# GLA head loop: new order for the decay factors, the output-gate eviction, the key transposes and the mean-square matmul on ScalarE, VectorE and TensorE

A Trainium2 kernel in raw Bass, reviewed for correctness before it was run.

## The reference

~~~python
import jax, jax.numpy as jnp
from jax import lax
import numpy as np
import math
D_MODEL = 1024
BATCH = 1
SEQ = 512
DEPTH = 1
GLA_HEADS = 4
GLA_KEY_DIM = D_MODEL // 2
GLA_VALUE_DIM = D_MODEL
GLA_HEAD_K = GLA_KEY_DIM // GLA_HEADS
GLA_HEAD_V = GLA_VALUE_DIM // GLA_HEADS
GATE_RANK = 16
GATE_NORMALIZER = 16.0
CHUNK = 64
POOL_GROUPS = 4
POOL_WIDTH = D_MODEL // 2
POOL_GROUP_W = POOL_WIDTH // POOL_GROUPS
POOL_OUT_GROUP_W = D_MODEL // POOL_GROUPS
POOL_WINDOWS = (2, 4, 8, 16)
N_BRANCHES = 2
D_FF = -(-8 * D_MODEL // (3 * 256)) * 256
IN_WIDTH = 2 * GLA_KEY_DIM + 2 * GLA_VALUE_DIM + 2 * GATE_RANK + POOL_WIDTH + N_BRANCHES * D_MODEL
EPS = 1e-6
def rmsnorm(x, g):
    xf = x.astype(jnp.float32)
    y = xf * lax.rsqrt(jnp.mean(xf * xf, axis=-1, keepdims=True) + EPS)
    return (y * g.astype(jnp.float32)).astype(x.dtype)
def gla_chunked(q, k, v, log_a, include_diag):
    bsz, heads, length, dk = q.shape
    dv = v.shape[-1]
    n = length // CHUNK
    q = q.reshape(bsz, heads, n, CHUNK, dk).astype(jnp.float32)
    k = k.reshape(bsz, heads, n, CHUNK, dk).astype(jnp.float32)
    v = v.reshape(bsz, heads, n, CHUNK, dv).astype(jnp.float32)
    b = jnp.cumsum(log_a.reshape(bsz, heads, n, CHUNK, dk).astype(jnp.float32), axis=3)
    b_last = b[:, :, :, -1:, :]
    q_e = q * jnp.exp(b)
    k_e = k * jnp.exp(-b)
    k_d = k * jnp.exp(b_last - b)
    mask = jnp.tril(jnp.ones((CHUNK, CHUNK), dtype=bool), 0 if include_diag else -1)
    scores = jnp.einsum('bhncd,bhnsd->bhncs', q_e, k_e)
    scores = jnp.where(mask, scores, 0.0)
    o_intra = jnp.einsum('bhncs,bhnse->bhnce', scores, v)
    kv = jnp.einsum('bhnsd,bhnse->bhnde', k_d, v)
    decay = jnp.exp(b_last[:, :, :, 0, :])
    def step(state, inp):
        kv_n, dec_n = inp
        return dec_n[..., None] * state + kv_n, state
    s0 = jnp.zeros((bsz, heads, dk, dv), jnp.float32)
    _, s_in = lax.scan(step, s0, (jnp.moveaxis(kv, 2, 0), jnp.moveaxis(decay, 2, 0)))
    s_in = jnp.moveaxis(s_in, 0, 2)
    o_inter = jnp.einsum('bhncd,bhnde->bhnce', q_e, s_in)
    return (o_intra + o_inter).reshape(bsz, heads, length, dv)
def to_heads(t, heads):
    bsz, length, width = t.shape
    return t.reshape(bsz, length, heads, width // heads).transpose(0, 2, 1, 3)
def multiscale_pool(u):
    bsz, length, _ = u.shape
    ug = u.reshape(bsz, length, POOL_GROUPS, POOL_GROUP_W).astype(jnp.float32)
    cs = jnp.concatenate([jnp.zeros((bsz, 1, POOL_GROUPS, POOL_GROUP_W), jnp.float32),
                          jnp.cumsum(ug, axis=1)], axis=1)
    pos = jnp.arange(length)[:, None]
    win = jnp.array(POOL_WINDOWS, dtype=jnp.int32)[None, :]
    lo = jnp.clip(pos - win // 2, 0, length)
    hi = jnp.clip(pos + win - win // 2, 0, length)
    gi = jnp.arange(POOL_GROUPS)[None, :]
    window_sum = cs[:, hi, gi] - cs[:, lo, gi]
    count = (hi - lo).astype(jnp.float32)[None, :, :, None]
    return window_sum / count - ug
def first_inputs(seed: int = 0) -> dict:
    key = jax.random.key(seed)
    ks = jax.random.split(key, 16)
    def nrm(k, shape, scale):
        return jax.random.normal(k, shape, jnp.float32) * scale
    return {
        'x': nrm(ks[0], (BATCH, SEQ, D_MODEL), 1.0),
        'norm_mix': 1.0 + nrm(ks[1], (DEPTH, D_MODEL), 0.05),
        'w_in': nrm(ks[2], (DEPTH, D_MODEL, IN_WIDTH), D_MODEL ** -0.5),
        'w_decay_up_fwd': nrm(ks[3], (DEPTH, GATE_RANK, GLA_KEY_DIM), GATE_RANK ** -0.5),
        'b_decay_fwd': nrm(ks[4], (DEPTH, GLA_KEY_DIM), 0.1),
        'w_decay_up_bwd': nrm(ks[5], (DEPTH, GATE_RANK, GLA_KEY_DIM), GATE_RANK ** -0.5),
        'b_decay_bwd': nrm(ks[6], (DEPTH, GLA_KEY_DIM), 0.1),
        'gla_norm': 1.0 + nrm(ks[7], (DEPTH, GLA_VALUE_DIM), 0.05),
        'w_branch_gla': nrm(ks[8], (DEPTH, GLA_VALUE_DIM, D_MODEL), GLA_VALUE_DIM ** -0.5),
        'w_pool_group': nrm(ks[9], (DEPTH, POOL_GROUPS, POOL_GROUP_W, POOL_OUT_GROUP_W), POOL_GROUP_W ** -0.5),
        'pool_scale': 1.0 + nrm(ks[10], (DEPTH, D_MODEL), 0.05),
        'w_out': nrm(ks[11], (DEPTH, D_MODEL, D_MODEL), D_MODEL ** -0.5),
        'norm_ffn': 1.0 + nrm(ks[12], (DEPTH, D_MODEL), 0.05),
        'w_ffn_in': nrm(ks[13], (DEPTH, D_MODEL, 2 * D_FF), D_MODEL ** -0.5),
        'w_ffn_out': nrm(ks[14], (DEPTH, D_FF, D_MODEL), D_FF ** -0.5),
        'norm_final': 1.0 + nrm(ks[15], (D_MODEL,), 0.05),
    }
def first_block(x, norm_mix, w_in, w_decay_up_fwd, b_decay_fwd, w_decay_up_bwd, b_decay_bwd,
              gla_norm, w_branch_gla, w_pool_group, pool_scale, w_out, norm_ffn,
              w_ffn_in, w_ffn_out, norm_final):
    bsz, length, _ = x.shape
    split_sizes = [GLA_KEY_DIM, GLA_KEY_DIM, GLA_VALUE_DIM, GLA_VALUE_DIM, GATE_RANK, GATE_RANK,
                   POOL_WIDTH, D_MODEL, D_MODEL]
    split_points = [int(p) for p in np.cumsum(split_sizes)[:-1]]
    for l in range(DEPTH):
        h = rmsnorm(x, norm_mix[l])
        proj = h @ w_in[l]
        q, k, v, r, lr_f, lr_b, u, g_a, g_b = jnp.split(proj, split_points, axis=-1)
        log_a_f = jax.nn.log_sigmoid((lr_f @ w_decay_up_fwd[l] + b_decay_fwd[l]).astype(jnp.float32)) / GATE_NORMALIZER
        log_a_b = jax.nn.log_sigmoid((lr_b @ w_decay_up_bwd[l] + b_decay_bwd[l]).astype(jnp.float32)) / GATE_NORMALIZER
        qh = to_heads(q, GLA_HEADS) * (GLA_HEAD_K ** -0.5)
        kh = to_heads(k, GLA_HEADS)
        vh = to_heads(v, GLA_HEADS)
        af = to_heads(log_a_f, GLA_HEADS)
        ab = to_heads(log_a_b, GLA_HEADS)
        o_fwd = gla_chunked(qh, kh, vh, af, include_diag=True)
        o_bwd = jnp.flip(gla_chunked(jnp.flip(qh, 2), jnp.flip(kh, 2), jnp.flip(vh, 2), jnp.flip(ab, 2),
                                     include_diag=False), 2)
        o = o_fwd + o_bwd
        o = o * lax.rsqrt(jnp.mean(o * o, axis=-1, keepdims=True) + EPS)
        o = o.transpose(0, 2, 1, 3).reshape(bsz, length, GLA_VALUE_DIM) * gla_norm[l].astype(jnp.float32)
        o = (o * jax.nn.silu(r.astype(jnp.float32))).astype(x.dtype)
        y_a = o @ w_branch_gla[l]
        pooled = multiscale_pool(u)
        y_b = jnp.einsum('blgc,gcd->blgd', pooled, w_pool_group[l]).reshape(bsz, length, D_MODEL)
        y_b = (y_b * pool_scale[l]).astype(x.dtype)
        merged = jax.nn.sigmoid(g_a) * y_a + jax.nn.sigmoid(g_b) * y_b
        x = x + merged @ w_out[l]
        h2 = rmsnorm(x, norm_ffn[l])
        gate, up = jnp.split(h2 @ w_ffn_in[l], 2, axis=-1)
        x = x + (jax.nn.silu(gate) * up) @ w_ffn_out[l]
    return rmsnorm(x, norm_final)
ATTN_HEADS = 8
ATTN_HEAD_DIM = 64
ATTN_WIDTH = ATTN_HEADS * ATTN_HEAD_DIM
DILATED_PATTERNS = ((128, 1), (512, 4), (2048, 16))
ATTN_BLOCK = 128
N_BUCKETS = 32
MAX_DISTANCE = 2048
NEG_INF = -1e30
HGRN_HEADS = 8
HGRN_KEY_DIM = 128
HGRN_VAL_DIM = 128
HGRN_FDIM = HGRN_HEADS * HGRN_KEY_DIM
HGRN_WIDTH = HGRN_HEADS * HGRN_VAL_DIM
HGRN_CHUNK = 64
IN_WIDTH_2 = 4 * ATTN_WIDTH + 2 * HGRN_FDIM + 2 * HGRN_WIDTH + 2 * D_MODEL
def rmsnorm_2(x, g):
    xf = x.astype(jnp.float32)
    y = xf * lax.rsqrt(jnp.mean(xf * xf, axis=-1, keepdims=True) + EPS)
    return (y * g.astype(jnp.float32)).astype(x.dtype)
def t5_bucket(dist):
    max_exact = N_BUCKETS // 2
    n = dist.astype(jnp.float32)
    large = max_exact + (jnp.log(jnp.maximum(n, 1.0) / max_exact)
                         / math.log(MAX_DISTANCE / max_exact)
                         * (N_BUCKETS - max_exact)).astype(jnp.int32)
    large = jnp.minimum(large, N_BUCKETS - 1)
    return jnp.where(dist < max_exact, dist, large)
def dilated_pattern(q, k, v, rel_bias, window, dilation):
    B, S, H, E = q.shape
    L = S // dilation
    span = window // dilation
    nb = -(-L // ATTN_BLOCK)
    Lp = nb * ATTN_BLOCK
    def to_sub(t):
        t = t.reshape(B, L, dilation, H, E).transpose(0, 2, 3, 1, 4)
        return jnp.pad(t, ((0, 0), (0, 0), (0, 0), (0, Lp - L), (0, 0)))
    def kv_blocks(t):
        tp = jnp.pad(to_sub(t), ((0, 0), (0, 0), (0, 0), (ATTN_BLOCK, 0), (0, 0)))
        prev = tp[:, :, :, :Lp].reshape(B, dilation, H, nb, ATTN_BLOCK, E)
        cur = tp[:, :, :, ATTN_BLOCK:].reshape(B, dilation, H, nb, ATTN_BLOCK, E)
        return jnp.concatenate([prev, cur], axis=4)
    qs = to_sub(q).reshape(B, dilation, H, nb, ATTN_BLOCK, E)
    ks, vs = kv_blocks(k), kv_blocks(v)
    qi = jnp.arange(ATTN_BLOCK)[:, None]
    kj = jnp.arange(2 * ATTN_BLOCK)[None, :]
    delta = qi + ATTN_BLOCK - kj
    band = (delta >= 0) & (delta <= span)
    key_pos = jnp.arange(nb)[:, None, None] * ATTN_BLOCK + kj[None] - ATTN_BLOCK
    mask = band[None] & (key_pos >= 0)
    bucket = t5_bucket(jnp.clip(delta, 0, None) * dilation)
    bias = rel_bias.astype(jnp.float32)[bucket].transpose(2, 0, 1)
    s = jnp.einsum('bdhnqe,bdhnke->bdhnqk', qs, ks) * (E ** -0.5) + bias[None, None, :, None]
    s = jnp.where(mask, s, NEG_INF)
    m = jnp.max(s, axis=-1, keepdims=True)
    p = jnp.exp(s - m)
    den = jnp.sum(p, axis=-1, keepdims=True)
    o = jnp.einsum('bdhnqk,bdhnke->bdhnqe', p, vs) / den
    lse = (m + jnp.log(den))[..., 0]
    o = o.reshape(B, dilation, H, Lp, E)[:, :, :, :L].transpose(0, 3, 1, 2, 4).reshape(B, S, H, E)
    lse = lse.reshape(B, dilation, H, Lp)[..., :L].transpose(0, 3, 1, 2).reshape(B, S, H)
    return o, lse
def dilated_attention(q, k, v, rel_bias):
    outs, lses = [], []
    for window, dilation in DILATED_PATTERNS:
        o, lse = dilated_pattern(q, k, v, rel_bias, window, dilation)
        outs.append(o)
        lses.append(lse)
    w = jax.nn.softmax(jnp.stack(lses, 0), axis=0)
    return jnp.einsum('gbsh,gbshe->bshe', w, jnp.stack(outs, 0))
def hgrn2_recurrence(q, f_raw, i, lb):
    B, S, H, DK = q.shape
    DV = i.shape[-1]
    C = HGRN_CHUNK
    nc = S // C
    f = lb + (1.0 - lb) * jax.nn.sigmoid(f_raw)
    g = jnp.log(f)
    k = 1.0 - f
    def chunks(t):
        return t.reshape(B, nc, C, H, t.shape[-1]).transpose(1, 0, 3, 2, 4)
    causal = jnp.tril(jnp.ones((C, C), dtype=bool))
    def step(state, inp):
        qc, kc, vc, gc = inp
        b = jnp.cumsum(gc, axis=2)
        o_inter = jnp.einsum('bhtk,bhkv->bhtv', qc * jnp.exp(b), state)
        diff = b[:, :, :, None, :] - b[:, :, None, :, :]
        decay = jnp.exp(jnp.where(causal[:, :, None], diff, -jnp.inf))
        a = jnp.einsum('bhtk,bhsk,bhtsk->bhts', qc, kc, decay)
        o_intra = jnp.einsum('bhts,bhsv->bhtv', a, vc)
        b_last = b[:, :, -1:, :]
        new_state = (jnp.exp(b_last[:, :, 0, :])[..., None] * state
                     + jnp.einsum('bhsk,bhsv->bhkv', kc * jnp.exp(b_last - b), vc))
        return new_state, o_inter + o_intra
    s0 = jnp.zeros((B, H, DK, DV), jnp.float32)
    _, o = lax.scan(step, s0, (chunks(q), chunks(k), chunks(i), chunks(g)))
    return o.transpose(1, 0, 3, 2, 4).reshape(B, S, H, DV)
def second_inputs(seed: int = 0) -> dict:
    key = jax.random.key(seed)
    ks = jax.random.split(key, 13)
    D = D_MODEL
    nrm = lambda k, shape, fan_in: jax.random.normal(k, shape, jnp.float32) * fan_in ** -0.5
    return {
        "x": jax.random.normal(ks[0], (BATCH, SEQ, D), jnp.float32),
        "c": jax.random.normal(ks[1], (BATCH, D), jnp.float32),
        "w_ada": nrm(ks[2], (DEPTH, D, 3 * D), D),
        "b_ada": 0.02 * jax.random.normal(ks[3], (DEPTH, 3 * D), jnp.float32),
        "norm_g": 1.0 + 0.05 * jax.random.normal(ks[4], (DEPTH, D), jnp.float32),
        "w_in": nrm(ks[5], (DEPTH, D, IN_WIDTH_2), D),
        "hgrn_onorm_g": 1.0 + 0.05 * jax.random.normal(ks[6], (DEPTH, HGRN_VAL_DIM), jnp.float32),
        "w_branch_a": nrm(ks[7], (DEPTH, ATTN_WIDTH, D), ATTN_WIDTH),
        "w_branch_b": nrm(ks[8], (DEPTH, HGRN_WIDTH, D), HGRN_WIDTH),
        "w_out": nrm(ks[9], (DEPTH, D, D), D),
        "rel_bias": 0.5 * jax.random.normal(ks[10], (N_BUCKETS, ATTN_HEADS), jnp.float32),
        "hgrn_lb": 0.5 * jax.random.normal(ks[11], (DEPTH + 1, HGRN_FDIM), jnp.float32),
        "final_g": 1.0 + 0.05 * jax.random.normal(ks[12], (D,), jnp.float32),
    }
def second_block(x, c, w_ada, b_ada, norm_g, w_in, hgrn_onorm_g, w_branch_a, w_branch_b,
              w_out, rel_bias, hgrn_lb, final_g):
    B, S, D = x.shape
    sizes = [ATTN_WIDTH] * 4 + [HGRN_FDIM, HGRN_FDIM, HGRN_WIDTH, HGRN_WIDTH, D_MODEL, D_MODEL]
    cuts = [int(v) for v in np.cumsum(sizes)[:-1]]
    lower_bounds = jnp.cumsum(jax.nn.softmax(hgrn_lb.astype(jnp.float32), axis=0), axis=0)
    for l in range(DEPTH):
        mod = jax.nn.silu(c) @ w_ada[l] + b_ada[l]
        shift, scale, gate = jnp.split(mod, 3, axis=-1)
        h = rmsnorm_2(x, norm_g[l]) * (1.0 + scale[:, None]) + shift[:, None]
        proj = h @ w_in[l]
        q_a, k_a, v_a, z_a, q_b, f_b, i_b, z_b, g_a, g_b = jnp.split(proj, cuts, axis=-1)
        heads_a = lambda t: t.astype(jnp.float32).reshape(B, S, ATTN_HEADS, ATTN_HEAD_DIM)
        o_a = dilated_attention(heads_a(q_a), heads_a(k_a), heads_a(v_a), rel_bias)
        o_a = o_a.reshape(B, S, ATTN_WIDTH).astype(x.dtype) * jax.nn.silu(z_a)
        heads_b = lambda t, e: t.astype(jnp.float32).reshape(B, S, HGRN_HEADS, e)
        lb = lower_bounds[l].reshape(HGRN_HEADS, HGRN_KEY_DIM)
        o_b = hgrn2_recurrence(jax.nn.silu(heads_b(q_b, HGRN_KEY_DIM)), heads_b(f_b, HGRN_KEY_DIM),
                               heads_b(i_b, HGRN_VAL_DIM), lb)
        o_b = rmsnorm_2(o_b, hgrn_onorm_g[l]).reshape(B, S, HGRN_WIDTH).astype(x.dtype) * jax.nn.silu(z_b)
        y = jax.nn.sigmoid(g_a) * (o_a @ w_branch_a[l]) + jax.nn.sigmoid(g_b) * (o_b @ w_branch_b[l])
        x = x + gate[:, None] * (y @ w_out[l])
    return rmsnorm_2(x, final_g)
def setup_inputs(seed=0):
    out = dict(first_inputs(seed))
    for name, value in second_inputs(seed + 1).items():
        if name != "x":
            out[name + "_2"] = value
    return out
def reference(
    x, norm_mix, w_in, w_decay_up_fwd, b_decay_fwd, w_decay_up_bwd, b_decay_bwd, gla_norm,
    w_branch_gla, w_pool_group, pool_scale, w_out, norm_ffn, w_ffn_in, w_ffn_out, norm_final,
    c_2, w_ada_2, b_ada_2, norm_g_2, w_in_2, hgrn_onorm_g_2, w_branch_a_2, w_branch_b_2,
    w_out_2, rel_bias_2, hgrn_lb_2, final_g_2,
):
    x = first_block(
        x, norm_mix, w_in, w_decay_up_fwd, b_decay_fwd, w_decay_up_bwd, b_decay_bwd, gla_norm,
        w_branch_gla, w_pool_group, pool_scale, w_out, norm_ffn, w_ffn_in, w_ffn_out,
        norm_final,
    )
    return second_block(
        x, c_2, w_ada_2, b_ada_2, norm_g_2, w_in_2, hgrn_onorm_g_2, w_branch_a_2, w_branch_b_2,
        w_out_2, rel_bias_2, hgrn_lb_2, final_g_2,
    )
_drawn_inputs = setup_inputs
def setup_inputs(seed=0):
    import zlib
    import numpy as np
    out = dict(_drawn_inputs(seed))
    spreads = {}
    factors = {'b_decay_fwd': 5.754,
     'b_decay_bwd': 5.541,
     'gla_norm': 3.584,
     'b_ada_2': 3.353,
     'norm_g_2': 2.896,
     'hgrn_onorm_g_2': 4.064,
     'hgrn_lb_2': 5.58}
    for name, (base, spread) in spreads.items():
        noise = np.random.default_rng([zlib.crc32(name.encode()), seed]).standard_normal(out[name].shape)
        drawn = base * np.exp(spread * noise) if base else spread * noise
        out[name] = __import__('jax').numpy.asarray(drawn.astype(out[name].dtype))
    for name, factor in factors.items():
        out[name] = (out[name] * factor).astype(out[name].dtype)
    return out
~~~

## The kernel before

This version passed the check below.

Parts that the change does not touch are left out, as marked.

~~~python
import concourse.bass as bass
from concourse import mybir
from contextlib import ExitStack
import math
import numpy as np
P = 128
DM = 1024
L = 512
KT = DM // P
TT = L // P
GLA_HEADS, DK, DV, CHUNK = 4, 128, 256, 64
NCH = L // CHUNK
RANK = 16
LR = 2 * RANK
POOL_WINDOWS = (2, 4, 8, 16)
NG = len(POOL_WINDOWS)
PAD = 8
D_FF = 2816
FT = D_FF // P
A_HEADS, AE = 8, 64
Q_ORDER = (3, 0, 2, 1)
AW = A_HEADS * AE
H_HEADS = 8
N_BUCKETS, MAX_DISTANCE = 32, 2048
PATTERNS = ((128, 1), (512, 4), (2048, 16))
NEG_INF = -1e30
EPS = 1e-6
LEVELS = 7
BW = 640
STRIP = 32
S_LEVELS = 5
N_MASKS = 5
C_Q, C_K, C_V, C_R = 0, 512, 1024, 2048
C_LR = 3072
C_U = C_LR + 2 * RANK
C_GA = C_U + 512
C_GB = C_GA + DM
D_QA, D_KA, D_VA, D_ZA = 0, 512, 1024, 1536
D_QB, D_FB, D_IB, D_ZB = 2048, 3072, 4096, 5120
D_GA, D_GB = 6144, 7168
R_NM, R_GN, R_PS, R_NF, R_BF, R_BB, R_NG2, R_ADA = 0, 8, 16, 24, 32, 36, 40, 48
R_LB0, R_LB1, R_NFIN, R_C, R_ON, R_FG = 72, 80, 88, 96, 104, 105
U_LR, U_HEAD, U_C, U_POOL, U_BR, U_OUT = 0, 1, 17, 23, 24, 28
U_FIN, U_FOUT, U_VAL, U_ATT, U_HG, U_G2 = 32, 54, 70, 74, 82, 98
U_BA, U_BB, U_OUT2, U_END = 102, 104, 108, 112
HEAD_U = (1, 6, 9, 14, 17)
def value_unit(h):
    return HEAD_U[h // 2 * 2] + 2
def gate_unit(h):
    return HEAD_U[h + 1] - 1
def first_tile(u):
    if u == 0:
# ... lines 53 to 64 left out
def shape_constants():
# ... lines 66 to 97 left out
    strip_sum = np.tile(np.eye(LR, dtype=f), (P // LR, P // LR))
    return {"strip_sum": strip_sum, "ident": ident, "masks": masks, "edge": edge, "hot": hot}
def build(nc, inp, out):
    f32, f32r, u8 = mybir.dt.float32, mybir.dt.float32r, mybir.dt.uint8
    ALU, ACT = mybir.AluOpType, mybir.ActivationFunctionType
    ds = bass.ds
    KB = 1024
    BASE = (nc.sbuf_base + 31) // 32 * 32
# ... lines 106 to 177 left out
    PW = KT * P
# ... lines 179 to 221 left out
    alpha_dram = nc.dram_tensor("alpha_scratch", (KT, P), f32, kind="Internal").ap()
    bias_dram = nc.dram_tensor("bias_scratch", (A_HEADS, BW), f32, kind="Internal").ap()
    ctx = ExitStack()
    with ctx:
        acc = [ctx.enter_context(nc.psum_tensor(f"acc{b}", [P, L], f32)) for b in range(4)]
        M = [ctx.enter_context(nc.psum_tensor(f"mid{b}", [P, L], f32)) for b in range(4)]
        hcs = M[3][:, S_LEVELS * 64:S_LEVELS * 64 + P]
        def sem(name):
            return ctx.enter_context(nc.semaphore(name))
# ... lines 231 to 278 left out
        s_gex = sem("gex")
        s_gfin = sem("gfin")
        s_gmask = sem("gmask")
        s_go = sem("go")
# ... lines 283 to 388 left out
        EARLY, LATE = slice(0, L // 2), slice(L // 2, L)
# ... lines 390 to 403 left out
        def used_before(u, lin=None):
            if isinstance(u, int) and lin is None:
                return first_tile(u - 1) if u >= 2 else 0
            return lin
# ... lines 408 to 416 left out
        def unit_count(u, slot):
            if isinstance(u, int):
                return 32 * ((u + 1) // 2) if u < U_POOL else 32 * (u // 2)
            return (u - slot) * 16
        def head_slot(u):
            return (u + 1) % 2
        def raw_free(sp, u):
# ... lines 424 to 460 left out
        ROWS = [("gla_norm", R_GN), ("pool_scale", R_PS), ("norm_ffn", R_NF),
# ... lines 462 to 471 left out
        def _(sp):
# ... lines 473 to 485 left out
            for h in range(GLA_HEADS):
                u = HEAD_U[h]
                load_pair(u, head_slot(u), w_in, C_Q + h * DK, C_K + h * DK)
                if h == 0:
                    sp.wait_ge(s_pool_prep, 3)
                    for name, r in ROWS:
                        row_load(sp, name, r)
                load(u + 1, head_slot(u + 1), kview(w_in, C_GA + h * 256, 256))
                if h % 2 == 0:
                    for a in range(2):
                        v = value_unit(h) + a
                        load(v, head_slot(v), kview(w_in[a * L:(a + 1) * L, :], C_V + h * DV, 2 * DV), nk=KT // 2,
                             ncol=2 * DV)
                load(gate_unit(h), head_slot(gate_unit(h)), kview(w_in, C_R + h * DV, 256))
            for j in range(2):
                load(U_C + j, j % 2, kview(w_in, C_U + j * 256, 256))
# ... lines 502 to 581 left out
        def _(act):
            A = nc.scalar.activation
            LN_EXP = "natural_log_exp_and_others"
# ... lines 585 to 644 left out
            def head_evict_qk(h):
                for c, dst, sc in ((0, gq, DK ** -0.5), (1, gk, 1.0)):
                    b, full, _ = TL(HEAD_U[h], c)
                    act.wait_ge(s_acc_full, full)
                    if later(h):
                        act.wait_ge(s_der, h * 6)
                    A(dst[:, :], acc[b][:, :], ACT.Copy, scale=sc).then_inc(s_acc_free[b], 1)
            for i in range(8):
# ... lines 653 to 655 left out
                if i == 7:
                    split_hi(act, 4, 1)
                    for c in range(2):
                        b, full, _ = TL(HEAD_U[0] + 1, c)
                        act.wait_ge(s_acc_full, full)
                        A(cols(sig_ga, c), acc[b][:, :], ACT.Copy).then_inc(s_acc_free[b], 1)
# ... lines 662 to 675 left out
            def head_evict_ga(h):
                for c in range(2):
                    b, full, _ = TL(HEAD_U[h] + 1, c)
                    act.wait_ge(s_acc_full, full)
                    A(cols(sig_ga, h * 2 + c), acc[b][:, :], ACT.Sigmoid).then_inc(s_acc_free[b], 1)
# ... lines 681 to 686 left out
            def head_evict_r(h):
                for c in range(2):
                    b, full, _ = TL(gate_unit(h), c)
                    act.wait_ge(s_acc_full, full)
                    if later(h):
                        act.wait_ge(s_gfin, h * 2 + 1)
                    A(gr[:, c, :], acc[b][:, :], ACT.Sigmoid).then_inc(s_r_sig, 1)
            def derive(h):
                for d in range(2):
                    b = cols(b_all, h + 4 * d)
                    last = b.rearrange("p (n c) -> p n c", c=CHUNK)[:, :, CHUNK - 1 if d == 0 else 0]
                    act.wait_ge(s_b_ready, 8)
                    act.wait_ge(s_consts, 3)
                    if later(h * 6 + 3 * d):
                        act.wait_ge(s_der, h * 6 + 3 * d)
                    A(ex[:, 0, :], b, ACT.Exp, scale=1.0 / 16).then_inc(s_gex, 1)
                    A(ex[:, 1, :], b, ACT.Exp, scale=-1.0 / 16).then_inc(s_gex, 1)
                    A(gfac[:, d, 0, 1 - d::2], last[:, d::2], ACT.Exp, scale=1.0 / 16).then_inc(s_gdec, 1)
                    A(gfac[:, d, 1, d::2], last[:, 1 - d::2], ACT.Exp, scale=1.0 / 16).then_inc(s_gdec, 1)
                    act.wait_ge(s_gdf, h * 2 + d + 1)
                    A(ex[:, 2, :], ex[:, 2, :], ACT.Exp, scale=1.0 / 16).then_inc(s_gex, 1)
            def gla_squares(g):
                for j in range(2):
                    act.wait_ge(s_go, g * 2 + j + 1)
                    A(ex[:, j, :], M[j][:, :], ACT.Square).then_inc(s_gsq, 1)
            def gla_sum_hi(g):
                act.wait_ge(s_gsq_sum, g * 2 + 1)
                A(exh[:, :], ex[:, 0, :], ACT.Copy).then_inc(s_gsq, 1)
            def gla_rs(g):
                nc.scalar.preload_act_table_set(LN_EXP)
                act.wait_ge(s_gsum, g + 1)
                A(ex[:, 2, :], M[2][:, :], ACT.Ln, bias=eps_col[:, :]).then_inc(s_ln, 1)
                act.wait_ge(s_ln, g + 1)
                A(ex[:, 2, :], ex[:, 2, :], ACT.Exp, scale=-0.5).then_inc(s_grs, 1)
            def head_split(u):
                split_hi(act, u, head_slot(u))
            def gate_split(h):
                u = gate_unit(h)
                if h % 2 == 0:
                    act.wait_ge(s_out_half, h // 2 + 1)
                    split_hi(act, u, head_slot(u), lin=0)
                else:
                    head_split(u)
            for c in range(2):
                act.wait_ge(*moved(HEAD_U[0] + 1, c))
                A(cols(sig_ga, c), cols(sig_ga, c), ACT.Sigmoid).then_inc(s_first_gate, 1)
            act.wait_ge(s_bias_out, 16)
            gate_split(0)
            head_evict_v(0)
            head_split(HEAD_U[1])
            head_evict_r(0)
            derive(0)
            for h in range(1, GLA_HEADS):
                g = h - 1
                head_split(HEAD_U[h] + 1)
                head_evict_qk(h)
                if h % 2 == 0:
                    head_split(value_unit(h))
                    head_evict_ga(h)
                    head_split(value_unit(h) + 1)
                    gate_split(h)
                    gla_squares(g)
                    gla_sum_hi(g)
                    head_evict_v(h)
                else:
                    gate_split(h)
                    head_evict_ga(h)
                if h % 2:
                    head_split(HEAD_U[h + 1])
                    gla_squares(g)
                    gla_sum_hi(g)
                else:
                    head_split(HEAD_U[h + 1])
                gla_rs(g)
                head_evict_r(h)
                derive(h)
            g = GLA_HEADS - 1
            for j in range(2):
                split_hi(act, U_C + j + 1, (j + 1) % 2)
                for c in range(2):
                    b, full, _ = TL(U_C, 2 * j + c)
                    act.wait_ge(s_acc_full, full)
                    act.wait_ge(s_upad_zero, 1)
                    A(upad[:, 2 * j + c, PAD:PAD + L], acc[b][:, :], ACT.Copy).then_inc(s_acc_free[b], 1)
            for j in range(4):
                if j < 3:
                    split_hi(act, U_C + 3 + j, (3 + j) % 2)
                else:
                    act.wait_ge(s_pw_in, 16)
                    act.wait_ge(s_b_ready, 8)
                    A(pwhi[:, :], pwraw[:, :], ACT.Copy).then_inc(s_unit_hi, 1)
                    split_hi(act, U_BR, 0, lin=first_tile(U_C + 5))
                if j == 0:
                    gla_squares(g)
                if j == 1:
                    gla_rs(g)
                if j == 2:
                    for m in range(NG):
                        act.wait_ge(s_gfin, 2 * GLA_HEADS + 1)
                        act.wait_ge(s_pooled, m + 1)
                        A(phi[:, m, :], upad[:, m, PAD:PAD + L], ACT.Copy).then_inc(s_p_hi, 1)
                    for k in range(KT):
                        A(ohi[:, k, :], o_all[:, k, :], ACT.Copy).then_inc(s_o_hi, 1)
                for c in range(2):
                    b, full, _ = TL(U_C, 4 + 2 * j + c)
                    act.wait_ge(s_acc_full, full)
                    act.wait_ge(s_der, 6 * GLA_HEADS)
                    A(gbm[:, 2 * j + c, :], acc[b][:, :], ACT.Sigmoid).then_inc(s_acc_free[b], 1)
                    if j == 0 and c == 0:
                        gla_sum_hi(g)
            for j in range(4):
                split_hi(act, U_BR + j + 1, (j + 1) % 2, lin=first_tile(U_POOL) if j == 0 else None)
                for c in range(2):
                    k = 2 * j + c
                    act.wait_ge(s_merged, k + 1)
                    A(mhi[:, k, :], sig_ga[:, k, :], ACT.Copy).then_inc(s_merge_hi, 1)
            act.wait_ge(s_merge_lo, KT)
            for j in range(4):
                for k in (2 * j, 2 * j + 1):
                    act.wait_ge(s_x_tr, KT + k + 1)
                    A(xres[:, k, :], M[k % 4][:, :], ACT.Copy).then_inc(s_x_res, 1)
                split_hi(act, U_OUT + j + 1, (U_OUT + j + 1) % 2)
                for k in (2 * j, 2 * j + 1):
                    act.wait_ge(*moved(U_OUT, k))
# ... lines 811 to 1106 left out
        def _(dve):
            V = nc.vector
            def hold(a=0):
                V.memset(tick[:, a * 6:a * 6 + 1], 0.0)
            def dve_low(u, slot, n=16 * P):
                dve.wait_ge(s_unit_lo, u)
                dve.wait_ge(s_unit_hi, u + 1)
                V.tensor_tensor(wlo[:, slot, 0:n], raw[:, slot, 0:n], whi[:, slot, 0:n].bitcast(f32), ALU.subtract)\
                    .then_inc(s_unit_lo, 1)
            for n, started in enumerate((s_gfin, s_a_out, s_apv, s_h_out, s_h_rs, s_unit_hi, s_unit_lo)):
                V.memset(tick[:, n + 1:n + 2], 0.0).then_inc(started, 1)
            V.memset(eps_col[:, :], EPS).then_inc(s_consts, 1)
# ... lines 1119 to 1186 left out
                V.tensor_tensor_scan(o, rst[:, :], a, 0.0, ALU.mult, ALU.add).then_inc(s_b_ready, 1)
            dve.wait_ge(s_cols, 2)
            lb0, lb1 = vcol[:, R_LB0:R_LB0 + 8], vcol[:, R_LB1:R_LB1 + 8]
            V.tensor_tensor(lbt[:, 2, :], lb0, lb1, ALU.max).then_inc(s_lb, 1)
            dve.wait_ge(s_lb, 1)
            V.tensor_tensor(lbt[:, 3, :], lb0, lbt[:, 2, :], ALU.subtract).then_inc(s_lb, 1)
            V.tensor_tensor(lbt[:, 4, :], lb1, lbt[:, 2, :], ALU.subtract).then_inc(s_lb, 1)
            dve.wait_ge(s_csig, 1)
            V.tensor_tensor(silu_c, vcol[:, R_C:R_C + KT], small[:, 24:32], ALU.mult).then_inc(s_silu_c, 1)
            dve.wait_ge(s_lb, 4)
            V.tensor_tensor(lbt[:, 5, :], lbt[:, 3, :], lbt[:, 4, :], ALU.add).then_inc(s_lb, 1)
            dve.wait_ge(s_lb, 5)
            V.reciprocal(lbt[:, 5, :], lbt[:, 5, :]).then_inc(s_lb, 1)
            dve.wait_ge(s_lb, 6)
            V.tensor_tensor(lbt[:, 0, :], lbt[:, 3, :], lbt[:, 5, :], ALU.mult).then_inc(s_lb, 1)
            dve.wait_ge(s_lb, 7)
            V.tensor_scalar(lbt[:, 1, :], lbt[:, 0, :], -1.0, 1.0, ALU.mult, ALU.add).then_inc(s_lb, 1)
            V.tensor_scalar(lbt[:, 2, :], lbt[:, 0, :], 1.0, -1.0, ALU.mult, ALU.add).then_inc(s_lb, 1)
            def gla_derive(h):
                dve.wait_ge(*moved(HEAD_U[h], 0))
                dve.wait_ge(*moved(HEAD_U[h], 1))
                dve.wait_ge(s_b_ready, 8)
                for d in range(2):
                    b = cols(b_all, h + 4 * d).rearrange("p (n c) -> p n c", c=CHUNK)
                    e = CHUNK - 1 if d == 0 else 0
                    last = b[:, :, e:e + 1].to_broadcast([P, NCH, CHUNK])
                    if later(h * 6 + 3 * d):
                        dve.wait_ge(s_der, h * 6 + 3 * d)
                    V.tensor_tensor(ex[:, 2, :].rearrange("p (n c) -> p n c", c=CHUNK), last, b, ALU.subtract)\
                        .then_inc(s_gdf, 1)
                    dve.wait_ge(s_gex, h * 6 + 3 * d + 1)
                    V.tensor_tensor(qe[:, d, :], gq[:, :], ex[:, 0, :], ALU.mult).then_inc(s_der, 1)
                    dve.wait_ge(s_gex, h * 6 + 3 * d + 2)
                    V.tensor_tensor(ke[:, d, :], gk[:, :], ex[:, 1, :], ALU.mult).then_inc(s_der, 1)
                    dve.wait_ge(s_gex, h * 6 + 3 * d + 3)
                    V.tensor_tensor(kd[:, d, :], gk[:, :], ex[:, 2, :], ALU.mult).then_inc(s_der, 1)
                for d in range(2):
                    dve.wait_ge(s_gdec, h * 4 + 2 * d + 2)
                    for out, src, c, done, n0 in ((qi, qe, 0, h * 6 + 3 * d + 1, 2 - 2 * d),
                                                  (kf, kd, 1, h * 6 + 3 * d + 3, 2 * d)):
                        dve.wait_ge(s_der, done)
                        n1 = n0 + NCH - 2
                        V.tensor_tensor(out[:, d, :].rearrange("p (n c) -> p n c", c=CHUNK)[:, n0:n1, :],
                                        src[:, d, :].rearrange("p (n c) -> p n c", c=CHUNK)[:, n0:n1, :],
                                        gfac[:, d, c, n0:n1].rearrange("p (n o) -> p n o", o=1)
                                        .to_broadcast([P, NCH - 2, CHUNK]), ALU.mult).then_inc(s_gfac, 1)
                    V.tensor_tensor(bdec[:, d, :], gfac[:, d, 0, 1 - d::2], gfac[:, d, 1, d::2], ALU.mult)\
                        .then_inc(s_gfac, 1)
                dve_low(HEAD_U[h + 1] + 1, head_slot(HEAD_U[h + 1] + 1))
                gla_key_transposes(h)
            def gla_key_transposes(h):
                dve.wait_ge(s_gfac, h * 6 + 5)
                B = 32
                for i in range(P // B):
                    for j in range(P // B):
                        src = [kf[i * B:(i + 1) * B, d, :].rearrange("p (t c) -> p t c", c=P)
                               [:, d:TT - 1 + d, j * B:(j + 1) * B] for d in range(2)]
                        dst = [kdT[j * B:(j + 1) * B, d, d:TT - 1 + d, i * B:(i + 1) * B] for d in range(2)]
                        V.transpose(dst[0], src[0])
                        last = V.transpose(dst[1], src[1])
                last.then_inc(s_kdT, 1)
            def head_r(h):
                for c in range(2):
                    b, _, _ = TL(gate_unit(h), c)
                    dve.wait_ge(s_r_sig, h * 2 + c + 1)
                    V.tensor_tensor(gr[:, c, :], gr[:, c, :], acc[b][:, :], ALU.mult).then_inc(s_acc_free[b], 1)
            def gla_mask(g):
                V.memset(ga_sc[:, :, :], 0.0).then_inc(s_gmask, 1)
                for d in range(2):
                    dve.wait_ge(s_gsc, g * 2 + d + 1)
                    dve.wait_ge(s_gmask, g * 3 + d + 1)
                    dve.wait_ge(s_masks, 1)
                    hold()
                    m = masks[:, d:d + 1, :].to_broadcast([P, TT, P])
                    V.copy_predicated(ga_sc[:, :, :], m, M[2 + d][:, :].rearrange("p (t c) -> p t c", c=P))\
                        .then_inc(s_gmask, 1)
            def gla_states(g):
                for n in range(TT - 1):
                    for d in range(2):
                        kv = state_bank(d, n)
                        dve.wait_ge(s_kv, g * 3 + (d + 1 if n < 2 else 3))
                        if n == 0:
                            V.tensor_copy(st[:, d, 0, :], kv).then_inc(s_gst, 1)
                        else:
                            t = n if d == 0 else TT - 1 - n
                            dve.wait_ge(s_gst, g * 6 + 2 * n + d - 1)
                            dve.wait_ge(s_gfac, g * 6 + 3 * d + 3)
                            V.scalar_tensor_tensor(st[:, d, n, :], st[:, d, n - 1, :], bdec[:, d, t:t + 1], kv,
                                                   ALU.mult, ALU.add).then_inc(s_gst, 1)
            def gla_square_sum(g):
                dve.wait_ge(s_gsq, g * 3 + 2)
                V.tensor_tensor(ex[:, 0, :], ex[:, 0, :], ex[:, 1, :], ALU.add).then_inc(s_gsq_sum, 1)
            def gla_sum_low(g):
                dve.wait_ge(s_gsq, g * 3 + 3)
                V.tensor_tensor(exl[:, :], ex[:, 0, :], exh[:, :].bitcast(f32), ALU.subtract).then_inc(s_gsq_sum, 1)
            def gla_final(g):
                dve.wait_ge(s_grs, g + 1)
                for j in range(2):
                    V.scalar_tensor_tensor(ex[:, j, :], M[j][:, :], col(vcol, g * 2 + (R_GN + j)), ex[:, 2, :],
                                           ALU.mult, ALU.mult).then_inc(s_gt, 1)
                for j in range(2):
                    b, _, free = TL(gate_unit(g), j)
                    dve.wait_ge(s_gt, g * 2 + j + 1)
                    dve.wait_ge(s_acc_free[b], free + 1)
                    V.tensor_tensor(cols(o_all, g * 2 + j), ex[:, j, :], gr[:, j, :], ALU.mult)\
                        .then_inc(s_gfin, 1)
            V.memset(upad[:, :, :], 0.0).then_inc(s_upad_zero, 1)
            head_r(0)
            gla_derive(0)
            for h in range(1, GLA_HEADS):
                gla_mask(h - 1)
                gla_states(h - 1)
                gla_square_sum(h - 1)
                gla_sum_low(h - 1)
                gla_final(h - 1)
                head_r(h)
                gla_derive(h)
            g = GLA_HEADS - 1
            gla_mask(g)
            gla_states(g)
            n_adds = 0
            for m, w in enumerate(POOL_WINDOWS):
                if m == NG - 1:
                    gla_square_sum(g)
                dve.wait_ge(*moved(U_C, m))
                if m > 0:
                    dve.wait_ge(s_pool_mid, m)
                if m > 0:
                    dve.wait_ge(s_pool_side, m)
                if m > 0:
                    dve.wait_ge(s_pooled, m)
                src, n, step, flip = upad[:, m, :], L + 2 * PAD, 1, 0
                while step < w:
                    n -= step
                    dst = (ptmp, ptmp2)[flip][:, 0:n]
                    V.tensor_tensor(dst, src[:, 0:n], src[:, step:step + n], ALU.add).then_inc(s_pool_add, 1)
                    n_adds += 1
                    if m == NG - 1 and step == 1:
                        gla_sum_low(g)
                    dve.wait_ge(s_pool_add, n_adds)
                    src, flip, step = dst, 1 - flip, step * 2
                sums = src[:, PAD - w // 2:PAD - w // 2 + L]
                edges = (ptmp, ptmp2)[flip]
                dve.wait_ge(s_edge_in, 16)
                for side, c0 in ((0, 0), (1, L - PAD)):
                    V.tensor_tensor(edges[:, side * PAD:(side + 1) * PAD], sums[:, c0:c0 + PAD],
                                    edge[:, m, side * PAD:(side + 1) * PAD], ALU.mult).then_inc(s_pool_edge, 1)
                u = upad[:, m, PAD:PAD + L]
                V.scalar_tensor_tensor(u[:, PAD:L - PAD], sums[:, PAD:L - PAD], 1.0 / w, u[:, PAD:L - PAD],
                                       ALU.mult, ALU.subtract).then_inc(s_pool_mid, 1)
                dve.wait_ge(s_pool_edge, 2 * m + 2)
                for side, c0 in ((0, 0), (1, L - PAD)):
                    V.tensor_tensor(u[:, c0:c0 + PAD], edges[:, side * PAD:(side + 1) * PAD], u[:, c0:c0 + PAD],
                                    ALU.subtract).then_inc(s_pool_side if side == 0 else s_pooled, 1)
            gla_final(g)
            dve.wait_ge(s_gfin, 2 * GLA_HEADS + 1)
            for g in range(NG):
                dve.wait_ge(s_p_hi, g + 1)
                dve.wait_ge(s_pool_mid, g + 1)
                dve.wait_ge(s_pool_side, g + 1)
                dve.wait_ge(s_pooled, g + 1)
                V.tensor_tensor(plo[:, g, :], upad[:, g, PAD:PAD + L], phi[:, g, :].bitcast(f32), ALU.subtract)\
                    .then_inc(s_p_lo, 1)
            for k in range(KT):
                dve.wait_ge(s_o_hi, k + 1)
# ... lines 1352 to 1391 left out
            def gate_up(i, lows, n=16 * P):
                for j in range(2):
# ... lines 1394 to 1409 left out
                    if j in lows:
                        dve_low(i * 2 + (U_FIN + 2 + j), j, n)
            gate_up(0, (1,))
            with dve.Fori(1, FT // 2 - 1) as i:
# ... lines 1414 to 1420 left out
            def ffn_out(i, last=False):
                for j in range(3 if last else 4):
# ... lines 1423 to 1431 left out
                    if j % 2:
# ... lines 1433 to 1438 left out
                        V.tensor_tensor(faa[:, 1, :], faa[:, 1, :], fsg[:, 1, :], ALU.add).then_inc(s_mid_acc, 1)
                    if last and j == 1:
                        dve.wait_ge(s_norm_acc, nth(1) + KT - 1)
                        dve.wait_ge(s_mid_acc, KT)
# ... lines 1443 to 1514 left out
            entry_lo(KT - 1, slice(0, L))
            dve_low(U_VAL + 2, 0)
            dve.wait_ge(s_norm_rs, 2)
            dve.wait_ge(s_norm_ht, KT + KT // 2)
# ... lines 1519 to 1552 left out
            def att_value_blocks(g):
# ... lines 1554 to 1556 left out
                B = 32
# ... lines 1558 to 1586 left out
            def hg_factors(g):
# ... lines 1588 to 1599 left out
                if not later(g):
                    dve_low(g * 2 + (U_HG + 3), 1)
                for lev in range(LEVELS):
                    half = 1 << lev
# ... lines 1604 to 1614 left out
                if later(g):
                    dve_low(g * 2 + (U_HG + 3), 1)
                for lev in range(LEVELS):
                    half = 1 << lev
# ... lines 1619 to 1740 left out
        def _(pool):
# ... lines 1742 to 1766 left out
            for u in range(3, U_POOL):
                if u in [HEAD_U[h + 1] + 1 for h in range(GLA_HEADS)]:
                    pool.wait_ge(s_unit_lo, u + 1)
                else:
                    split_lo(pool, u, head_slot(u))
            pool.wait_ge(s_unit_hi, U_POOL + 1)
            nc.gpsimd.tensor_tensor(pwlo[:, :], pwraw[:, :], pwhi[:, :].bitcast(f32), ALU.subtract)\
# ... lines 1774 to 1790 left out
        def _(pe):
# ... lines 1792 to 1812 left out
            def units(u0, n, xh=hhi, xl=hlo, nk=KT, ncol=2 * P, ready=None, base=0):
                per = ncol // P
                for m in range(n):
                    pe.wait_ge(s_unit_lo, u0 + m + 1)
                    if m == 0 and ready is not None:
                        unit_as_ready(u0, u0 % 2, ready, base, per, xh, xl, nk)
                        continue
# ... lines 1820 to 1835 left out
            for t in range(TT):
                keep_clock(x_bank(KT - 1), (17, 0, 5, 0)[t])
                pe.wait_ge(s_x_n, t + 1)
                for k in range(KT):
                    if t == 0 and k == 4:
                        pe.wait_ge(s_cols, 1)
                    last = nc.tensor.transpose(x_bank(k)[:, t * P:(t + 1) * P], xnat[:, t, k * P:(k + 1) * P],
# ... lines 1843 to 1850 left out
            for m in range(KT // strips):
                pe.wait_ge(s_norm_lo, (m + 1) * strips)
                for h in (hhi, hlo):
                    for c in range(strips):
                        k = m * strips + c
                        last = mm(acc[b][c * LR:(c + 1) * LR, :], wlr[:, k, :], h[:, k, :].bitcast(f32),
                                  start=(m == 0 and h is hhi), stop=(m == 1 and h is hlo), skip_group_check=True)
                if m == 0:
                    pe.wait_ge(s_rows_in, 12 * 16)
# ... lines 1860 to 1879 left out
            def head_tile(u, j):
                tile(u, j, head_slot(u), j)
            def decay(i):
                if i == 1:
# ... lines 1884 to 1902 left out
            def gla_scores(g):
                for d in range(2):
                    pe.wait_ge(s_der, g * 6 + 3 * d + 3)
                    if d == 0:
                        pe.wait_ge(s_gfin, g * 2 + 1)
                        pe.wait_ge(s_b_ready, 8)
                    for t in range(TT):
# ... lines 1910 to 1937 left out
            def gla_out(g):
                pe.wait_ge(s_gst, g * 6 + 6)
                for j in range(2):
# ... lines 1941 to 1950 left out
                    last.then_inc(s_go, 1)
            def gla_sum(g):
                pe.wait_ge(s_gsq_sum, g * 2 + 2)
                mm(M[2][:, :], mean_dv[:, :], exh[:, :], start=True, stop=False)
                mm(M[2][:, :], mean_dv[:, :], exl[:, :], start=False, stop=True).then_inc(s_gsum, 1)
            def head_values(h, a):
                u = value_unit(h) + a
                pe.wait_ge(s_unit_lo, u + 1)
                for t in range(TT):
                    b, _, free = TL(value_unit(h), t)
                    if a == 0:
                        pe.wait_ge(s_acc_free[b], free)
                    ts = slice(t * P, (t + 1) * P)
                    for k in range(KT // 2):
                        kk, ws = a * (KT // 2) + k, slice(k * L, (k + 1) * L)
                        h_, l_ = whi[:, head_slot(u), ws], wlo[:, head_slot(u), ws]
                        mm(acc[b][:, :], hhi[:, kk, ts], h_, start=(kk == 0), stop=False)
                        mm(acc[b][:, :], hhi[:, kk, ts], l_, start=False, stop=False)
                        last = mm(acc[b][:, :], hlo[:, kk, ts], h_, start=False, stop=(kk == KT - 1))
                    if a == 1:
                        last.then_inc(s_acc_full, 1)
                if a == 0:
                    last.then_inc(s_out_half, 1)
            def head_iteration(h):
                g, u = h - 1, HEAD_U[h]
                if h > 0:
                    pe.wait_ge(s_unit_lo, u + 1)
                    head_tile(u, 0)
                    head_tile(u, 1)
                    gla_scores(g)
                pe.wait_ge(s_unit_lo, u + 2)
                head_tile(u + 1, 0)
                if h == 0:
                    decay(4)
                    decay(5)
                elif h % 2:
                    gla_kv(g)
                head_tile(u + 1, 1)
                if h == 0:
                    decay(6)
                    decay(7)
                elif h % 2:
                    gla_out(g)
                else:
                    gla_kv(g)
                if h % 2 == 0:
                    head_values(h, 0)
                    if h > 0:
                        gla_out(g)
                    head_values(h, 1)
                pe.wait_ge(s_unit_lo, gate_unit(h) + 1)
                head_tile(gate_unit(h), 0)
                if h > 0:
                    gla_sum(g)
                head_tile(gate_unit(h), 1)
            for h in range(GLA_HEADS):
                head_iteration(h)
            g = GLA_HEADS - 1
            pe.wait_ge(s_unit_lo, U_C + 1)
            for j in range(2):
                tile(U_C, j, 0, j)
            gla_scores(g)
            pe.wait_ge(s_unit_lo, U_C + 1 + 1)
            b, _, free = TL(U_C, 2)
            pe.wait_ge(s_acc_free[b], free)
            pe_part(b, 1, 0, 0, KT)
            tile(U_C, 3, 1, 1)
            gla_kv(g)
            for m in range(2, 6):
                pe.wait_ge(s_unit_lo, U_C + m + 1)
                tile(U_C, 2 * m, m % 2, 0)
                if m == 2:
                    gla_out(g)
                tile(U_C, 2 * m + 1, m % 2, 1)
                if m == 2:
                    gla_sum(g)
            pe.wait_ge(s_unit_lo, U_POOL + 1)
            for gr_ in range(NG):
                pe.wait_ge(s_p_lo, gr_ + 1)
                for j in range(2):
                    b, _, free = TL(U_POOL, 2 * gr_ + j)
                    if later(free):
                        pe.wait_ge(s_acc_free[b], free)
                    ws = slice(gr_ * 2 * P + j * P, gr_ * 2 * P + (j + 1) * P)
                    mm(acc[b][:, :], pwhi[:, ws], phi[:, gr_, :], start=True, stop=False)
                    mm(acc[b][:, :], pwhi[:, ws], plo[:, gr_, :], start=False, stop=False)
                    mm(acc[b][:, :], pwlo[:, ws], phi[:, gr_, :], start=False, stop=True)\
                        .then_inc(s_acc_full, 1)
            pe.wait_ge(s_o_lo, KT)
            units(U_BR, 4, ohi, olo)
            for t in range(TT):
                pe.wait_ge(s_x_in[t], 32)
            pe.wait_ge(s_gfin, 2 * GLA_HEADS + 1)
            for m in range(4):
                for k in (2 * m, 2 * m + 1):
                    if k >= 4:
                        pe.wait_ge(s_x_res, k - 3)
                    for t in range(TT):
                        last = nc.tensor.transpose(M[k % 4][:, t * P:(t + 1) * P], xnat[:, t, k * P:(k + 1) * P],
                                                   ident[:, :])
                    last.then_inc(s_x_tr, 1)
# ... lines 2052 to 2096 left out
            for part, o, done in ((EARLY, M[2], s_mid_sum), (LATE, acc[b], s_acc_full)):
                for k in range(FT // 2):
# ... lines 2099 to 2101 left out
                    last = mm(o[:, part], wlo[:, 1, ws], ahi[:, n, part], start=False, stop=(k == FT // 2 - 1))
                    if part is LATE and k == 4:
                        entry_mean(EARLY)
                last.then_inc(done, 1)
# ... lines 2106 to 2110 left out
            def att_scores(g, first, end):
# ... lines 2112 to 2114 left out
                for m in range(first, end):
                    q = Q_ORDER[m]
                    for a in range(2):
                        b, c0 = score_bank(q, a)
                        r = slice(a * AE, (a + 1) * AE)
                        if q == 0 and a == 0:
                            pe.wait_ge(s_a_out, g + 1)
                        if m == 3:
# ... lines 2123 to 2174 left out
            def value_group(n):
                half = KT // 2
                for a in range(2):
# ... lines 2178 to 2188 left out
                    for k, t in steps:
                        b, _, free = TL(U_VAL, n * TT + t)
                        kk, ts, ws = a * half + k, slice(t * P, (t + 1) * P), slice(k * L, (k + 1) * L)
                        if n == 0:
                            pe.wait_ge(s_norm_lo, nth(2) + entry_count(kk, EARLY if t < TT // 2 else LATE) + 1)
                            if a == 1 and t == 0 and k == 0:
                                pe.wait_ge(s_val_half, 4)
                            if a == 1 and t == 0 and k == 2:
                                pe.wait_ge(s_unit_lo, U_VAL + 2)
                            if a == 0 and t == 0 and k == 2:
                                entry_mean(LATE)
                            if a == 1 and t == 0 and k == 1:
                                norm_mean(1)
                        if kk == 0:
# ... lines 2203 to 2223 left out
            def hg_levels(g, levels):
                if levels[0] == 1:
                    if isinstance(g, int) and g == 0:
                        pe.wait_ge(s_a_out, A_HEADS // 2 + 1)
                for n in levels:
# ... lines 2229 to 2343 left out
_INS = ["x", "norm_mix", "w_in", "w_decay_up_fwd", "b_decay_fwd", "w_decay_up_bwd", "b_decay_bwd", "gla_norm",
# ... lines 2345 to 2347 left out
def kernel(**inputs):
# ... lines 2349 to 2354 left out
    for name, a in [(n, inputs[n]) for n in _INS] + list(shape_constants().items()):
        a = _np.ascontiguousarray(a)
        arrays[f"in_{name}_dram"] = a
        aps[name] = nc.dram_tensor(f"in_{name}_dram", a.shape, _mybir.dt.from_np(a.dtype), kind="ExternalInput").ap()
    y = nc.dram_tensor("out_0_dram", (1, L, DM), _mybir.dt.float32, kind="ExternalOutput").ap()
# ... lines 2360 to 2363 left out
~~~

## The change

The change takes the per-head decay work (`derive` on ScalarE, `gla_derive` on VectorE) off the path behind the output-gate projection, so it can start before that projection's tiles are ready. After `gla_rs`, the `Exp` calls of `derive` then follow `Ln`/`Exp` directly, with the gate's `Sigmoid` coming last, which avoids a switch of activation table between them. On TensorE the mean-square matmul of the previous head is issued before the gate tiles for even heads. `dve_low` and the key transposes leave `gla_derive` and are called from the head loop.

~~~diff
--- before.py
+++ after.py
@@ -733,10 +733,10 @@
             act.wait_ge(s_bias_out, 16)
             gate_split(0)
             head_evict_v(0)
             head_split(HEAD_U[1])
+            derive(0)
             head_evict_r(0)
-            derive(0)
             for h in range(1, GLA_HEADS):
                 g = h - 1
                 head_split(HEAD_U[h] + 1)
                 head_evict_qk(h)
@@ -757,10 +757,11 @@
                     gla_sum_hi(g)
                 else:
                     head_split(HEAD_U[h + 1])
                 gla_rs(g)
+                act.wait_ge(s_gfin, h * 2 + 1)
+                derive(h)
                 head_evict_r(h)
-                derive(h)
             g = GLA_HEADS - 1
             for j in range(2):
                 split_hi(act, U_C + j + 1, (j + 1) % 2)
                 for c in range(2):
@@ -1231,10 +1232,8 @@
                                         gfac[:, d, c, n0:n1].rearrange("p (n o) -> p n o", o=1)
                                         .to_broadcast([P, NCH - 2, CHUNK]), ALU.mult).then_inc(s_gfac, 1)
                     V.tensor_tensor(bdec[:, d, :], gfac[:, d, 0, 1 - d::2], gfac[:, d, 1, d::2], ALU.mult)\
                         .then_inc(s_gfac, 1)
-                dve_low(HEAD_U[h + 1] + 1, head_slot(HEAD_U[h + 1] + 1))
-                gla_key_transposes(h)
             def gla_key_transposes(h):
                 dve.wait_ge(s_gfac, h * 6 + 5)
                 B = 32
                 for i in range(P // B):
@@ -1290,18 +1289,22 @@
                     dve.wait_ge(s_acc_free[b], free + 1)
                     V.tensor_tensor(cols(o_all, g * 2 + j), ex[:, j, :], gr[:, j, :], ALU.mult)\
                         .then_inc(s_gfin, 1)
             V.memset(upad[:, :, :], 0.0).then_inc(s_upad_zero, 1)
+            gla_derive(0)
+            gla_key_transposes(0)
             head_r(0)
-            gla_derive(0)
+            dve_low(HEAD_U[1] + 1, head_slot(HEAD_U[1] + 1))
             for h in range(1, GLA_HEADS):
                 gla_mask(h - 1)
                 gla_states(h - 1)
                 gla_square_sum(h - 1)
                 gla_sum_low(h - 1)
                 gla_final(h - 1)
+                gla_derive(h)
                 head_r(h)
-                gla_derive(h)
+                dve_low(HEAD_U[h + 1] + 1, head_slot(HEAD_U[h + 1] + 1))
+                gla_key_transposes(h)
             g = GLA_HEADS - 1
             gla_mask(g)
             gla_states(g)
             n_adds = 0
@@ -1997,11 +2000,13 @@
                     head_values(h, 0)
                     if h > 0:
                         gla_out(g)
                     head_values(h, 1)
+                if h > 0 and h % 2 == 0:
+                    gla_sum(g)
                 pe.wait_ge(s_unit_lo, gate_unit(h) + 1)
                 head_tile(gate_unit(h), 0)
-                if h > 0:
+                if h % 2:
                     gla_sum(g)
                 head_tile(gate_unit(h), 1)
             for h in range(GLA_HEADS):
                 head_iteration(h)
~~~

## The check

The check is the build for the chip, then a run in the instruction-level simulator with its race detector on. The run must end, and the outputs must be finite and agree with the reference within bounds. The ways it can end:

A. it passes
B. a data race: two accesses to the same memory (SBUF, PSUM or DRAM) that nothing orders, a PSUM bank conflict among them
C. a semaphore race: a wait that different increments can meet, or an increment or clear that is not ordered with a wait and can change what the wait sees
D. deadlock or hang: instructions wait on each other for ever, whether the build finds the cycle, the simulator stops, or the run times out
E. NaN or inf turns up in an output or on the way
F. wrong values: finite, but they differ from the reference by more than the check allows
G. a read of memory that was never written or still holds another tile's data, or an access out of bounds
H. the build refuses the kernel: no space, an operand or instruction that the hardware rules do not allow, or a check of the builder such as low-precision accumulation
I. the chip stops the program with an error

## The review, before the run

**`ex`, ScalarE against VectorE (main risk).** `derive(h)` overwrites `ex[:, 0]` and `ex[:, 1]`, which `gla_final(h-1)` reads. The old order was protected by the `s_gfin` wait inside `head_evict_r(h)`. The new code states it directly: `act.wait_ge(s_gfin, h * 2 + 1)`. `s_gfin` starts at 1 from the tick memset and gains 2 per head, so 2h+1 means both multiplies of head h-1 are done.

**`ex[:, 2]` on VectorE alone.** `gla_derive(h)` now follows `gla_final(h-1)` without the `s_r_sig` wait between them. The two readers of `ex[:, 2]` increment `s_gt`. `gla_final` waits for `g * 2 + j + 1`, up to 2g+2, before its last multiply, so both reads have finished. ScalarE's write in `gla_rs` is covered by `s_grs`.

**`qe`, `ke`, `qi`, `kf`, `kdT`, `gfac`, `bdec`.** Their TensorE readers (`gla_scores`, `gla_kv`, `gla_out`) all precede `gla_sum(h-1)` in TensorE order. `gla_final(h-1)` waits on `s_grs`, which follows `s_gsum`, so `gla_derive(h)` cannot overtake them. Old `gfac` readers finish before `gla_final`, through the `s_gfac` waits of the transposes and `gla_states`. `gq`/`gk` keep `act.wait_ge(s_der, h * 6)`.

**Transposes.** Each direction adds three to `s_gfac` (qi, kf, bdec), so both `kf` writes are done at 6h+5, the value waited for. Moving the call does not alter that. `s_kdT` still rises once per head, four in all.

**`gr`.** ScalarE writes it after `s_gfin`, `head_r` waits on `s_r_sig`, and `gla_final` waits on `s_acc_free[b]` at `free + 1`. This is unchanged.

**Deadlock, head 0.** `derive(0)` and `gla_derive(0)` need only the evicted q/k, `s_b_ready` at 8, `s_consts` at 3 and each other. The handshake `s_gdf` 1, `s_gex` 1–3, `s_der` 3, then the second direction, closes without the gate tiles. `gate_split(0)`, `head_evict_v(0)` and the split of unit 6 come earlier on ScalarE, so TensorE can compute unit 5 meanwhile. Then `head_r(0)` runs. `dve_low(7)` needs `s_unit_lo` 7 from Pool and `s_unit_hi` 8 from the split of unit 7, which follows `head_evict_r(0)`.

**Deadlock, head 2.** `gla_sum(1)` waits for `s_gsq_sum` 4 before any tile of unit 13. ScalarE reaches `gla_squares(1)` after `gate_split(2)`, which needs `s_out_half` 2 from the first half of the values. It also needs `s_go` 4 from `gla_out(1)`. Both are earlier on TensorE. VectorE's mask, states and sums need no gate tile of head 2. ScalarE's `gla_sum_hi(1)` precedes `head_evict_v(2)`, so no bank closes a cycle.

**Heads 1 and 3.** `dve_low(10)`, `dve_low(15)` and `dve_low(18)` still follow `head_r` of heads 1, 2 and 3. The splits they need on ScalarE still follow `head_evict_r`. `gla_sum` runs once each for g = 0, 1, 2, then in the tail for 3.

**PSUM.** `gla_sum` writes `M[2]` after `gla_out`, which waits for `s_gst` 6g+6, and after `s_gsq_sum`. The score and state readers are therefore gone. The next scores wait for `s_gfin`, after ScalarE's `Ln` read. `s_acc_full` order does not change.

**Semaphore races.** `s_unit_lo` has two incrementers, chained by `dve_low`'s wait on `u` and Pool's on `u + 1`. Increments of `s_acc_free[b]` are ordered by TensorE's reuse of the bank. The others touched have one incrementing engine, apart from `s_unit_hi`, which VectorE's tick memset raises once before ScalarE's splits.

**Numerics.** The arithmetic is unchanged. The Trainium skill's page on ScalarE activation LUTs lists a set with both exp and ln, so `Exp` after `gla_rs` has its function. Loads of a missing set are inserted.

**Least trusted place.** The first write of `ex[:, 2]` in `gla_derive(0)` used to follow `s_r_sig`, hence ScalarE's `s_bias_out` wait. It now has only `moved(...)` and `s_b_ready` 8. It would race if the left-out allocation laid those bytes over the bias staging. ScalarE's bias wait stands before the value eviction, well ahead of `derive(0)`, which does not suggest such an overlap. Every later `gla_derive(0)` write follows `s_gex`, and so that wait.

A 86%, B 6%, C 1%, D 3%, E 1%, F 1%, G 1%, H 1%, I 0%.

Forecast: A

## The result

The version passed the check. It also gave the right result on a Trainium2 chip.

## An earlier try

An earlier version of this change failed with a data race:

~~~text
RaceCondition: Single-core race (core 0)
WRITE(ex_102) without proper synchronization with prior op WRITE(ex_102) which is Activation instruction #93, but this WRITE is only synchronized with Activation instructions through #92.
Prior Instruction I-720 : ACT Activation wait:S[der]>=6 out=[dt.float32@ex_102_set:[[1536, 128], [1, 512]]] in=[dt.float32@b_all_87_set+512:[[4096, 128], [1, 512]], 0, 0.0625, 0] func=ActivationFunctionType.Exp  update:S[gex]++1
Current Instruction I-2107 : DVE TensorScalarPtr wait:S[grs]>=1 out=[dt.float32@ex_102_set:[[1536, 128], [1, 512]]] in=[dt.float32@mid0_set:[[512, 128], [1, 512]], dt.float32@vcol_60_set+8:[[128, 128], [1, 1]], dt.float32@ex_102_set+1024:[[1536, 128], [1, 512]]] op0=AluOpType.mult reverse0=False op1=AluOpType.mult reverse1=False apply_transpose=False is_tensor_scalar_addr=False is_scalar_tensor_tensor=True is_tensor_tensor_scan=False negate_second_output=False  update:S[gt]++1
~~~

From that version to this one:

~~~diff
--- before.py
+++ after.py
@@ -752,18 +752,19 @@
                     gate_split(h)
                     head_evict_ga(h)
                 if h % 2:
                     head_split(HEAD_U[h + 1])
                     gla_squares(g)
                     gla_sum_hi(g)
                 else:
                     head_split(HEAD_U[h + 1])
                 gla_rs(g)
+                act.wait_ge(s_gfin, h * 2 + 1)
                 derive(h)
                 head_evict_r(h)
             g = GLA_HEADS - 1
             for j in range(2):
                 split_hi(act, U_C + j + 1, (j + 1) % 2)
                 for c in range(2):
                     b, full, _ = TL(U_C, 2 * j + c)
                     act.wait_ge(s_acc_full, full)
                     act.wait_ge(s_upad_zero, 1)
~~~

## Which parts matter

Each of these was run through the same check:

- the change without its part at lines 737 to 738 (from `head_evict_r(0)`) of the kernel before: passed the check
- the change without its part at lines 761 to 762 (from `head_evict_r(h)`) of the kernel before: passed the check
- the change without its part at lines 1235 to 1236 (from `dve_low(HEAD_U[h + 1] + 1, head_slot(HEAD_U[h + 1] + 1))`) of the kernel before: failed with a data race ("RaceCondition: Single-core race (core 0) / WRITE(kdT_105) without proper synchronization with prior op WRITE(kdT_105) which is DVE instruction #83, but this WRITE is only synchronized with DVE instructions through #80. / Prior Instruction I-2038 : DVE StreamTranspose wait:S[gfac]>=5 out=[dt.float32@kdT_105_set:[[1024, 32], [128, 3], [1, 32]]] in=[dt.float32@kf_109_set:[[1024, 32], [128, 3], [1, 32]]] ")

## Why

**`ex[:, 0]` and `ex[:, 1]`, ScalarE against VectorE.** This is the place where a small slip breaks the change. In the kernel before, `derive(h)` stood after `head_evict_r(h)`, whose `act.wait_ge(s_gfin, h * 2 + 1)` guards `gr`. That wait also happened to hold `derive(h)` back until `gla_final(h-1)` was done. Moving `derive(h)` above `head_evict_r(h)` removes that cover, and the line `act.wait_ge(s_gfin, h * 2 + 1)` before `derive(h)` puts it back. `s_gfin` is 1 from the tick memset and gains 2 per head, so 2h+1 means both last multiplies of head h-1 are finished.

The earlier try lacked only that line and failed. The prior instruction is an `Exp` into `ex` offset 0 from `b_all` offset 512, waiting `S[der]>=6`. That is `derive(1)`, d = 0: column block h + 4d = 1, and h*6 = 6. The current instruction waits `S[grs]>=1` and reads `mid0` and `vcol` offset 8 (R_GN). That is `gla_final(0)`, j = 0, writing `ex[:, 0, :]`. `s_der` at 6 only says that head 0's `qe`, `ke` and `kd` are done, which comes well before `gla_final(0)`. An exponential could then land in the slot before, between or after the write and read of `gla_final`.

The run without the part at lines 761 to 762 agrees. It restores `head_evict_r(h)` before `derive(h)`, the inner wait covers again, and it passes.

**`ex[:, 2]` on VectorE.** `gla_derive(h)` now follows `gla_final(h-1)` directly. Both readers of `ex[:, 2]` increment `s_gt`, and the second loop waits `s_gt` at `g * 2 + j + 1`, up to 2h for g = h-1, before the last multiply. The reads are over before `gla_derive(h)` writes. ScalarE's own `Exp` into `ex[:, 2]` waits for `s_gdf`.

**`qe`, `ke`, `qi` and `gfac`.** The old wait of `head_r(h)` on `s_r_sig` no longer precedes `gla_derive(h)`. The order now rests on a chain. TensorE issues scores, kv and out of head h-1 before `gla_sum(h-1)`. `gla_rs` waits for `s_gsum`, and `gla_final` waits for `s_grs`. `gfac` is covered the same way, because `gla_sum` needs `s_gsq_sum`, and VectorE reaches that only after `gla_states` has waited for `s_gfac` at 6g+6.

**`kdT` and the moved calls.** The transposes must run once per head. Without the part at lines 1235 to 1236, the old call inside `gla_derive` stays beside the new one. The prior instruction reported waits `S[gfac]>=5` (h = 0) and writes `kdT` from offset 0, the block i = j = 0, d = 0. The second call is the natural other writer, but the printed message stops before it. This run shows that the deletion and the new call belong together.

**Deadlock.** On ScalarE, `gla_rs(g)` stands before the new `s_gfin` wait. On VectorE, `gla_final(g)` waits for `s_grs` from it and only then raises `s_gfin`. After that `gla_derive(h)` and `derive(h)` exchange `s_gdf` and `s_gex`, and neither needs a gate tile. `dve_low` of the next unit stands after `head_r(h)`; the split it needs follows `head_evict_r(h)` on ScalarE. For head 2, the one even head that runs `gla_sum(g)`, it now precedes the gate tiles, and its inputs come from work earlier on all three engines.

**Head 0.** The run without the part at lines 737 to 738 passes, so `gla_derive(0)` before `head_r(0)` works with either ScalarE order.

**Not settled.** The TensorE move of `gla_sum` was not run alone. Whether `ex[:, 2]` shares bytes with the bias staging sits in left-out lines; the passing check reported no race there. The speed gain and the saved table switch are not run.

## On a chip

This version also gave the right result on a Trainium2 chip. By the Trainium skill's page on ScalarE activation LUTs, a function missing from the active table set writes wrong values without a fault; a compiler pass normally prevents this by placing the load, and a new order of `Exp` and `Sigmoid` is worth a chip run. Nothing shown says whether the simulator models that.

## The review in hindsight

The forecast was right. The deciding step is the first paragraph: "The old order was protected by the `s_gfin` wait inside `head_evict_r(h)`. The new code states it directly". It found the protection that the move had stripped away, counted 2h+1, and matched it to the added line. The earlier try, which lacked that line, raced on the first of these two slots, `ex[:, 0]`.

One small gap: the review calls `ex[:, 0]` and `ex[:, 1]` slots that `gla_final(h-1)` "reads". `gla_final` first writes them and then reads them, and the race reported was write against write. The same wait covers both, so the conclusion stands.

The least trusted place, the first `ex[:, 2]` write of head 0, was a fair doubt that left-out lines keep open to a reader. The full run and the run without lines 737 to 738 both have that write in its new place, and neither raced.

## What to carry to other kernels

When a block of work moves ahead of another on one engine, list the waits inside the block it passes: a wait written for one buffer may be the only thing that orders another. If so, the moved block needs that order stated at its new place, as `act.wait_ge(s_gfin, h * 2 + 1)` does here; check also that the count can still be reached there without the block that was passed. When a call moves out of a helper, check that it still runs once per trip; with the calls left in both places, the run failed with a race on `kdT`.
